# A change to a kernel

A Trainium2 kernel in raw Bass for eight cores. Each change is traced through the code before it is run; then its result is given, and at the end why.

## The reference

~~~python
import jax, jax.numpy as jnp
from jax import lax
import numpy as np
D_MODEL = 1024
BATCH = 8
SEQ = 2048
DEPTH = 2
GRID_W = 64
CTX_LEN = 256
N_HEADS = 8
HEAD_DIM = 64
ATTN_W = N_HEADS * HEAD_DIM
CONV_W = 512
CONV_K = 3
NA_ROWS = 8
NA_COLS = 16
D_FF = 2816
N_EXPERTS = 8
TOP_K = 2
N_DENSE = (DEPTH + 1) // 2
N_MOE = DEPTH // 2
PROJ_W = 3 * ATTN_W + 3 * CONV_W
EPS = 1e-6
NEG_INF = -1e30
kernel_name = "hybrid_natten_shortconv_moe_dit_block"
def rmsnorm(x, g):
    xf = x.astype(jnp.float32)
    y = xf * lax.rsqrt(jnp.mean(xf * xf, axis=-1, keepdims=True) + EPS)
    return y.astype(x.dtype) * g
def modulate(x, g, shift, scale):
    return rmsnorm(x, g) * (1 + scale) + shift
def heads(t):
    return t.reshape(*t.shape[:-1], N_HEADS, HEAD_DIM)
def split_proj(p):
    a, cw = ATTN_W, CONV_W
    q = p[..., :a]
    k = p[..., a:2 * a]
    v = p[..., 2 * a:3 * a]
    bg = p[..., 3 * a:3 * a + cw]
    cg = p[..., 3 * a + cw:3 * a + 2 * cw]
    u = p[..., 3 * a + 2 * cw:]
    return q, k, v, bg, cg, u
def neighbourhood_attention(q, k, v, k_ctx, v_ctx, rpb):
    b, s, h, dh = q.shape
    rows = s // GRID_W
    kh = min(NA_ROWS, rows)
    scale = dh ** -0.5
    q = q.reshape(b, rows, GRID_W, h, dh)
    k = k.reshape(b, rows, GRID_W, h, dh)
    v = v.reshape(b, rows, GRID_W, h, dh)
    r = jnp.arange(rows)
    row_start = jnp.clip(r - kh // 2, 0, rows - kh)
    key_rows = row_start[:, None] + jnp.arange(kh)[None, :]
    k_rows = k[:, key_rows]
    v_rows = v[:, key_rows]
    col = jnp.arange(GRID_W)
    col_start = jnp.clip(col - NA_COLS // 2, 0, GRID_W - NA_COLS)
    in_win = (col[None, :] >= col_start[:, None]) & (col[None, :] < col_start[:, None] + NA_COLS)
    dr = key_rows - r[:, None]
    dc = jnp.clip(col[None, :] - col[:, None], -(NA_COLS - 1), NA_COLS - 1)
    bias = rpb[:, (dr + NA_ROWS - 1)[:, None, :, None], (dc + NA_COLS - 1)[None, :, None, :]]
    s_loc = jnp.einsum('brchd,briwhd->bhrciw', q, k_rows).astype(jnp.float32) * scale + bias[None].astype(jnp.float32)
    s_loc = jnp.where(in_win[:, None, :], s_loc, NEG_INF)
    s_ctx = jnp.einsum('brchd,blhd->bhrcl', q, k_ctx).astype(jnp.float32) * scale
    n_loc = kh * GRID_W
    p = jax.nn.softmax(jnp.concatenate([s_loc.reshape(b, h, rows, GRID_W, n_loc), s_ctx], axis=-1), axis=-1).astype(v.dtype)
    p_loc = p[..., :n_loc].reshape(b, h, rows, GRID_W, kh, GRID_W)
    p_ctx = p[..., n_loc:]
    o = jnp.einsum('bhrciw,briwhd->brchd', p_loc, v_rows) + jnp.einsum('bhrcl,blhd->brchd', p_ctx, v_ctx)
    return o.reshape(b, s, h * dh)
def context_attention(q, k, v):
    b, l, h, dh = q.shape
    s = jnp.einsum('blhd,bmhd->bhlm', q, k).astype(jnp.float32) * (dh ** -0.5)
    p = jax.nn.softmax(s, axis=-1).astype(v.dtype)
    return jnp.einsum('bhlm,bmhd->blhd', p, v).reshape(b, l, h * dh)
def short_conv(u, bg, cg, w_conv):
    s = u.shape[1]
    z = jnp.pad(cg * u, ((0, 0), (CONV_K // 2, CONV_K // 2), (0, 0)))
    y = z[:, 0:s] * w_conv[0]
    for tap in range(1, CONV_K):
        y = y + z[:, tap:tap + s] * w_conv[tap]
    return bg * y
def merge_branches(h, y_attn, y_conv, w_attn_out, w_conv_out, w_gate, b_gate, w_out):
    gates = jax.nn.sigmoid(h @ w_gate + b_gate)
    merged = gates[..., :D_MODEL] * (y_attn @ w_attn_out) + gates[..., D_MODEL:] * (y_conv @ w_conv_out)
    return merged @ w_out
def swiglu(h, wg, wu, wd):
    return (jax.nn.silu(h @ wg) * (h @ wu)) @ wd
def moe_swiglu(h, w_router, w_exp_gate, w_exp_up, w_exp_down):
    logits = (h @ w_router).astype(jnp.float32)
    top_val, top_idx = lax.top_k(logits, TOP_K)
    top_p = jax.nn.softmax(top_val, axis=-1)
    combine = jnp.einsum('...k,...ke->...e', top_p, jax.nn.one_hot(top_idx, N_EXPERTS, dtype=jnp.float32)).astype(h.dtype)
    y = combine[..., 0:1] * swiglu(h, w_exp_gate[0], w_exp_up[0], w_exp_down[0])
    for e in range(1, N_EXPERTS):
        y = y + combine[..., e:e + 1] * swiglu(h, w_exp_gate[e], w_exp_up[e], w_exp_down[e])
    return y
def setup_inputs(seed: int = 0) -> dict:
    key = jax.random.key(seed)
    ks = jax.random.split(key, 26)
    f32 = jnp.float32
    D = D_MODEL
    def nrm(k, shape, scale):
        return jax.random.normal(k, shape, f32) * scale
    return {
        "x": nrm(ks[0], (BATCH, SEQ, D), 1.0),
        "c": nrm(ks[1], (BATCH, D), 1.0),
        "ctx": nrm(ks[2], (BATCH, CTX_LEN, D), 1.0),
        "c_ctx": nrm(ks[3], (D,), 1.0),
        "w_ada": nrm(ks[4], (DEPTH, D, 6 * D), 0.5 * D ** -0.5),
        "b_ada": nrm(ks[5], (DEPTH, 6 * D), 0.02),
        "norm_mix": 1.0 + nrm(ks[6], (DEPTH, D), 0.02),
        "norm_ffn": 1.0 + nrm(ks[7], (DEPTH, D), 0.02),
        "w_in": nrm(ks[8], (DEPTH, D, PROJ_W), D ** -0.5),
        "w_conv": nrm(ks[9], (DEPTH, CONV_K, CONV_W), CONV_K ** -0.5),
        "rpb": nrm(ks[10], (DEPTH, N_HEADS, 2 * NA_ROWS - 1, 2 * NA_COLS - 1), 0.2),
        "w_attn_out": nrm(ks[11], (DEPTH, ATTN_W, D), ATTN_W ** -0.5),
        "w_conv_out": nrm(ks[12], (DEPTH, CONV_W, D), CONV_W ** -0.5),
        "w_gate": nrm(ks[13], (DEPTH, D, 2 * D), D ** -0.5),
        "b_gate": nrm(ks[14], (DEPTH, 2 * D), 0.02),
        "w_out": nrm(ks[15], (DEPTH, D, D), D ** -0.5),
        "w_ffn_gate": nrm(ks[16], (N_DENSE, D, D_FF), D ** -0.5),
        "w_ffn_up": nrm(ks[17], (N_DENSE, D, D_FF), D ** -0.5),
        "w_ffn_down": nrm(ks[18], (N_DENSE, D_FF, D), D_FF ** -0.5),
        "w_router": nrm(ks[19], (N_MOE, D, N_EXPERTS), D ** -0.5),
        "w_exp_gate": nrm(ks[20], (N_MOE, N_EXPERTS, D, D_FF), D ** -0.5),
        "w_exp_up": nrm(ks[21], (N_MOE, N_EXPERTS, D, D_FF), D ** -0.5),
        "w_exp_down": nrm(ks[22], (N_MOE, N_EXPERTS, D_FF, D), D_FF ** -0.5),
        "norm_final": 1.0 + nrm(ks[23], (D,), 0.02),
    }
def reference(x, c, ctx, c_ctx, w_ada, b_ada, norm_mix, norm_ffn, w_in, w_conv, rpb,
              w_attn_out, w_conv_out, w_gate, b_gate, w_out, w_ffn_gate, w_ffn_up, w_ffn_down,
              w_router, w_exp_gate, w_exp_up, w_exp_down, norm_final):
    s_lat = x.shape[1]
    cond_lat = jax.nn.silu(c)
    cond_ctx = jax.nn.silu(c_ctx)
    for l in range(DEPTH):
        last = l == DEPTH - 1
        mod_lat = (cond_lat @ w_ada[l] + b_ada[l])[:, None, :]
        mod_ctx = cond_ctx @ w_ada[l] + b_ada[l]
        sh1, sc1, g1, sh2, sc2, g2 = jnp.split(mod_lat, 6, axis=-1)
        sh1c, sc1c, g1c, sh2c, sc2c, g2c = jnp.split(mod_ctx, 6, axis=-1)
        h = modulate(x, norm_mix[l], sh1, sc1)
        hc = modulate(ctx, norm_mix[l], sh1c, sc1c)
        q, k, v, bg, cg, u = split_proj(h @ w_in[l])
        if last:
            kv_c = hc @ w_in[l][:, ATTN_W:3 * ATTN_W]
            k_c, v_c = kv_c[..., :ATTN_W], kv_c[..., ATTN_W:]
        else:
            q_c, k_c, v_c, bg_c, cg_c, u_c = split_proj(hc @ w_in[l])
        y_attn = neighbourhood_attention(heads(q), heads(k), heads(v), heads(k_c), heads(v_c), rpb[l])
        y_conv = short_conv(u, bg, cg, w_conv[l])
        x = x + g1 * merge_branches(h, y_attn, y_conv, w_attn_out[l], w_conv_out[l], w_gate[l], b_gate[l], w_out[l])
        if not last:
            yc_attn = context_attention(heads(q_c), heads(k_c), heads(v_c))
            yc_conv = short_conv(u_c, bg_c, cg_c, w_conv[l])
            ctx = ctx + g1c * merge_branches(hc, yc_attn, yc_conv, w_attn_out[l], w_conv_out[l], w_gate[l], b_gate[l], w_out[l])
        h = modulate(x, norm_ffn[l], sh2, sc2)
        if not last:
            h = jnp.concatenate([h, modulate(ctx, norm_ffn[l], sh2c, sc2c)], axis=1)
        if l % 2 == 0:
            y = swiglu(h, w_ffn_gate[l // 2], w_ffn_up[l // 2], w_ffn_down[l // 2])
        else:
            y = moe_swiglu(h, w_router[l // 2], w_exp_gate[l // 2], w_exp_up[l // 2], w_exp_down[l // 2])
        x = x + g2 * y[:, :s_lat]
        if not last:
            ctx = ctx + g2c * y[:, s_lat:]
    return rmsnorm(x, norm_final)
~~~

## The kernel

This version passes the check below. Parts that the changes do not touch are left out, as marked.

~~~python
from contextlib import ExitStack
import numpy as np
import concourse.bass as bass
import concourse.mybir as mybir
from concourse.bass_utils import run_bass_kernel_spmd
F32 = mybir.dt.float32
BF16 = mybir.dt.bfloat16
I32 = mybir.dt.int32
AF = mybir.ActivationFunctionType
ALU = mybir.AluOpType
AX = mybir.AxisListType
D = 1024
S_LAT = 2048
L_CTX = 256
T_ALL = S_LAT + L_CTX
# ... lines 16 to 18 left out
TILES = [(0, 512), (512, 512), (1024, 512), (1536, 512), (2048, 256)]
# ... lines 20 to 25 left out
TL_ALL = [0, 1, 2, 3, 4]
class Sig:
    def __init__(self, nc, stack, book, name, step=1):
        self.sem = stack.enter_context(nc.semaphore("s_" + name))
# ... lines 30 to 34 left out
    def tick(self, *key):
        self.n += self.step
        self.new[key] = self.n
        return self.step
# ... lines 39 to 48 left out
    def wait_ge(self, sig, *key):
        v = sig.at(*key)
        if self.seen.get(sig, 0) < v:
            self.e.wait_ge(sig.sem, v)
            self.seen[sig] = v
    def wait_all(self, sig):
        v = sig.total()
        if self.seen.get(sig, 0) < v:
            self.e.wait_ge(sig.sem, v)
            self.seen[sig] = v
# ... lines 59 to 61 left out
ND = 2
# ... lines 63 to 75 left out
        self.lo = 16512
        self.hi = 229344
    def take(self, name, shape, dt, hi=False):
        size = 4 if dt in (F32, I32) else 2
        for d in shape[1:]:
            size *= d
        size = (size + 31) // 32 * 32
        if hi:
            self.hi -= size
            off = self.hi
        else:
            off = self.lo
            self.lo += size
        if self.lo > self.hi:
            raise ValueError(f"sbuf: {name} {self.lo} {self.hi}")
        return self.nc.alloc_sbuf_tensor_at("s_" + name, shape, dt, offset=off)
class Space:
    pass
def v3(t, a):
    return t.rearrange("p (a b) -> p a b", a=a)
# ... lines 96 to 111 left out
def steps(g, n=1):
    for _ in range(n):
        if g is None or next(g, "END") == "END":
            return
def x_ready(e, K, l, n, k, ti):
# ... lines 117 to 123 stand in the diff
    t = pe.e
    def group(bank, n, lhs, rhs, k=8):
        for i in range(k):
            ins = t.matmul(bank[:, :n], lhsT=lhs(i), rhs=rhs(i), start=(i == 0), stop=(i == k - 1))
        return ins
    def norm(l, n, tiles):
        for ti in tiles:
            N = TILES[ti][1]
            for k in range(8):
                if k == 0:
                    pe.wait_ge(K.sd, "free", l, n, ti)
                pe.wait_ge(K.sq, l, n, ti, k)
                t.matmul(K.banks[5][:, :N], lhsT=K.onesb[:], rhs=K.sq_t[k % 2][:, :N], start=(k == 0), stop=(k == 7)).then_inc(
                    K.ss.sem, K.ss.tick(l, n, ti, k))
                yield
            yield
# ... lines 140 to 148 stand in the diff
                ins = t.matmul(K.banks[0][:, o:o + 2], lhsT=slab[:, k, m4 * 128:(m4 + 1) * 128], rhs=K.condS[:, 2 * k:2 * k + 2],
# ... lines 150 to 160 stand in the diff
        for h in range(2):
# ... lines 162 to 168 left out
    def tok_norm(cs):
        for c in cs:
            t0, ti = c * 128, c // 4
# ... lines 172 to 189 left out
    for l in range(2):
        last = l == 1
        tl_q = TL_ALL[:4] if last else TL_ALL
        if last:
# ... lines 194 to 196 left out
                ins = t.matmul(K.banks[0][:, 0:8], lhsT=K.onesf[:], rhs=K.ws_t[:, k * 8:(k + 1) * 8], start=(k == 0), stop=(k == 7))
# ... lines 198 to 205 stand in the diff
        for hp in range(4):
            ring = K.ring_t[l][hp % 2]
            w_q, w_k, w_v = (v3(ring[:, i * 1024:(i + 1) * 1024], 8) for i in range(3))
# ... lines 209 to 211 left out
                pe.wait_ge(K.oev, l, hp - 1, nU - 1)
# ... lines 213 to 225 stand in the diff
                    if g >= 5:
                        pe.wait_ge(*K.proj_freed[(l, hp, g - 5)])
                    if what == "v":
# ... lines 229 to 232 left out
                    else:
                        w = w_q if what == "q" else w_k
                        ins = group(K.banks[b], N, lambda k: w[:, k, :], lambda k: K.hv(k, ti))
                    ins.then_inc(K.proj.sem, K.proj.tick(l, hp, what, ti))
                    K.bank_of[(l, hp, what, ti)] = b
# ... lines 238 to 244 stand in the diff
                    if s >= 2:
                        pe.wait_ge(K.ptc, l, hp, s - 2)
                    for j, (c0, wd, vt) in enumerate(chunks_of(units[s][1])):
                        ins = t.transpose(out=K.ptb[s % 2][0:wd, j * 128:(j + 1) * 128], in_=K.Pb[s % 3][:, c0:c0 + wd], identity=K.identb[:])
# ... lines 249 to 272 left out
                if 0 <= s < nU:
# ... lines 274 to 277 left out
                    for j, (c0, wd, vt) in enumerate(ch):
# ... lines 279 to 288 stand in the diff
            pe.wait_ge(K.ldring[l][j % 2], 4 + j)
            ws = [v3(ring[:, i * 1024:(i + 1) * 1024], 8) for i in range(3)]
            for ti in tl_q:
                N = TILES[ti][1]
                for i, what in enumerate(("b", "c", "u")):
# ... lines 294 to 297 left out
                    ins.then_inc(K.cp.sem, K.cp.tick(l, j, what, ti))
# ... lines 299 to 301 left out
        for hi, hf in enumerate(HALVES[l]):
# ... lines 303 to 313 left out
            for m in range(8):
# ... lines 315 to 319 left out
                for ti in hf:
                    t0, N = TILES[ti]
                    for half in range(2):
# ... lines 323 to 336 left out
                        src = K.yaT[l] if half == 0 else K.ycT[l]
# ... lines 338 to 343 left out
            for gi, (m0, cnt) in enumerate(WO_GROUPS):
# ... lines 345 to 347 left out
                for mm in range(cnt):
                    m2 = m0 + mm
                    for ti in hf:
                        t0, N = TILES[ti]
# ... lines 352 to 370 left out
        for gi, (j0, G) in enumerate(GR):
# ... lines 372 to 376 left out
            for ix in range(6):
                if ix < 5:
                    ti = ix
                    N = TILES[ti][1]
# ... lines 381 to 396 left out
                if ix >= 1:
                    ti = ix - 1
                    N = TILES[ti][1]
                    t0 = TILES[ti][0]
# ... lines 401 to 411 left out
    for _ in tok_norm(range(8, 16)):
# ... lines 413 to 482 left out
def act_program(K, act):
    a = act.e
    hist = []
    def norm(l, n, tiles):
        for ti in tiles:
            t0, N = TILES[ti]
            for k in range(8):
                x_ready(act, K, l, n, k, ti)
                if len(hist) >= 2:
                    act.wait_ge(K.ss, *hist[-2])
                a.activation(out=K.sq_t[k % 2][:, :N], in_=K.xT[:, k, t0:t0 + N], func=AF.Square).then_inc(K.sq.sem, K.sq.tick(l, n, ti, k))
                hist.append((l, n, ti, k))
                yield
            act.wait_ge(K.ss, l, n, ti, 7)
            if K.last_norm:
                K.sd.new[("free", l, n, ti)] = K.sd.n
                act.wait_ge(K.tn, *K.last_norm, 7)
            else:
                K.sd.new[("free", l, n, ti)] = 0
            a.activation(out=K.sd_t[:, :N], in_=K.banks[5][:, :N], func=AF.Ln, bias=K.epst[:], scale=1.0 / D).then_inc(K.sd.sem, K.sd.tick(l, n, ti))
            act.wait_ge(K.sd, l, n, ti)
            a.activation(out=K.rs_t[:, :N], in_=K.sd_t[:, :N], func=AF.Exp, scale=-0.5).then_inc(K.rs.sem, K.rs.tick(l, n, ti))
            K.last_norm = (l, n, ti)
            yield
            if n == 1:
                act.wait_ge(K.mg, 0, 7, ti, 1, "g")
# ... lines 509 to 514 stand in the diff
                    K.h.sem, K.h.tick(l, n, ti, k))
                yield
# ... lines 517 to 541 left out
            a.activation(out=dst[:, h * 512:(h + 1) * 512], in_=K.banks[b0 + h][:, :], func=AF.Copy).then_inc(K.rbev.sem, K.rbev.tick(name, h))
# ... lines 543 to 549 stand in the diff
        if last:
            act.wait_ge(K.cvm)
            act.wait_ge(K.yc, 0, 3)
# ... lines 553 to 565 stand in the diff
                    act.wait_ge(K.proj, l, hp, "q", ti)
                    a.activation(out=K.qT[l][:, t0:t0 + N], in_=K.banks[K.bank_of[(l, hp, "q", ti)]][:, :N], func=AF.Copy, scale=0.125).then_inc(
# ... lines 568 to 570 left out
                a.activation(out=K.Vt[l][:, ti * 4:ti * 4 + n4, :], in_=v3(K.banks[K.bank_of[(l, hp, "v", ti)]][:, :N], n4), func=AF.Copy).then_inc(
                    K.qv.sem, K.qv.tick(l, hp, "v", ti))
            for s in range(-3, nU + 1):
# ... lines 574 to 583 left out
                if 0 <= u < nU:
                    lo = 0 if units[u][1] is not None else 512
# ... lines 586 to 591 left out
        for j in range(4):
            for ti in tl_q:
                t0, N = TILES[ti]
# ... lines 595 to 597 left out
                a.activation(out=K.bgs[l][:, t0:t0 + N], in_=K.banks[K.bank_of[(l, "cv", j, "b", ti)]][:, :N], func=AF.Copy).then_inc(
# ... lines 599 to 606 left out
        for hi, hf in enumerate(HALVES[l]):
# ... lines 608 to 610 left out
            for m in range(8):
                for ti in hf:
                    N = TILES[ti][1]
# ... lines 614 to 633 left out
        for gi, (j0, G) in enumerate(GR):
            for ti in TL_ALL:
                N = TILES[ti][1]
# ... lines 637 to 649 left out
    for _ in tok_norm(range(8, 16)):
# ... lines 651 to 681 left out
    act.wait_all(K.scat)
# ... lines 683 to 695 left out
def dve_program(K, dve):
    v = dve.e
    hist = []
    def norm(l, n, tiles):
        for ti in tiles:
# ... lines 701 to 706 stand in the diff
                if len(hist) >= 2:
                    dve.wait_ge(K.h, *hist[-2])
# ... lines 709 to 726 stand in the diff
                dve.wait_ge(K.rb, name, k - 2)
# ... lines 728 to 730 left out
    def tok_norm(cs):
        for c in cs:
# ... lines 733 to 738 left out
            v.scalar_tensor_tensor(out=K.lg[:, c, :], in0=K.banks[5][:, c * 8:(c + 1) * 8], scalar=rsc, in1=K.cvb_t[:], op0=ALU.mult, op1=ALU.add).then_inc(
# ... lines 740 to 746 left out
            v.tensor_tensor(out=K.htok(c), in0=K.tnw[:, :], in1=K.shbc[:], op=ALU.add).then_inc(K.htk.sem, K.htk.tick(c))
            yield
# ... lines 749 to 766 stand in the diff
            ins.then_inc(K.wp.sem, K.wp.tick())
            K.bank_freed[("abc", 0)] = K.bank_freed[("abc", 1)] = (K.cvb,)
            K.bank_freed[("shbc", 0)] = K.bank_freed[("shbc", 1)] = (K.cvb,)
# ... lines 770 to 777 stand in the diff
            dve.wait_all(K.fd)
# ... lines 779 to 781 left out
        dve.wait_ge(K.ldmask, l)
        for hp in range(4):
            dve.wait_ge(K.ldbias, l, hp)
            if hp > 0:
                dve.wait_ge(K.sc, l, hp - 1, nU - 1)
            for dr in range(15):
                ins = v.tensor_tensor(out=K.biasb[l][:, dr * 64:(dr + 1) * 64], in0=K.biasf[l][:, dr * 64:(dr + 1) * 64], in1=K.maskt[l][:], op=ALU.add)
# ... lines 789 to 794 stand in the diff
                u = s + 2
                if 0 <= u < nU:
                    lo = 0 if units[u][1] is not None else 512
# ... lines 798 to 800 left out
                    v.tensor_reduce(out=K.nmx[u % 3][:], in_=K.S_t[u % 2][:, lo:768], axis=AX.X, op=ALU.max, negate=True).then_inc(K.mx.sem, K.mx.tick(l, hp, u))
# ... lines 802 to 808 left out
                if 0 <= u < nU:
                    lo = 0 if units[u][1] is not None else 512
# ... lines 811 to 813 left out
# ... lines 814 to 821 stand in the diff
                t0, N = TILES[ti]
                dve.wait_ge(K.bc, l, j, "c", ti)
                dve.wait_ge(K.cp, l, j, "u", ti)
                v.tensor_tensor(out=K.zz[l][:, t0:t0 + N], in0=K.t1[ci % 2][:, :N], in1=K.banks[K.bank_of[(l, "cv", j, "u", ti)]][:, :N], op=ALU.mult).then_inc(
                    K.z.sem, K.z.tick(l, j, "u", ti))
                ci += 1
            w0, w1, w2 = (K.vcol(280 + l * 12 + i * 4 + j) for i in range(3))
            dve.wait_ge(K.z, l, j, "u", tl_q[-1])
            ranges = [(0, S_LAT)] if last else [(0, S_LAT), (S_LAT, T_ALL)]
            for (b, e) in ranges:
                z, y = K.zz[l], K.yt[l]
                v.tensor_scalar(out=y[:, b:e], in0=z[:, b:e], scalar1=w1, scalar2=None, op0=ALU.mult).then_inc(K.cvs.sem, K.cvs.tick(l, j, b, 0))
                dve.wait_ge(K.cvs, l, j, b, 0)
                v.scalar_tensor_tensor(out=y[:, b + 1:e], in0=z[:, b:e - 1], scalar=w0, in1=y[:, b + 1:e], op0=ALU.mult, op1=ALU.add).then_inc(
                    K.cvs.sem, K.cvs.tick(l, j, b, 1))
                dve.wait_ge(K.cvs, l, j, b, 1)
                v.scalar_tensor_tensor(out=y[:, b:e - 1], in0=z[:, b + 1:e], scalar=w2, in1=y[:, b:e - 1], op0=ALU.mult, op1=ALU.add).then_inc(
# ... lines 839 to 844 left out
        for hi, hf in enumerate(HALVES[l]):
# ... lines 846 to 851 left out
            for m in range(8):
                for ti in hf:
                    t0, N = TILES[ti]
# ... lines 855 to 860 left out
                    v.tensor_tensor(out=K.mrg[l][:, m, t0 - tb:t0 - tb + N], in0=K.t1[0][:, :N], in1=K.t1[1][:, :N], op=ALU.add).then_inc(K.mr.sem, K.mr.tick(l, m, ti))
                    steps(g5)
            for m2 in range(8):
                for ti in hf:
                    t0, N = TILES[ti]
                    w = 0 if ti < 4 else 1
                    dve.wait_ge(K.wo, l, m2, ti)
                    v.scalar_tensor_tensor(out=K.xT[:, m2, t0:t0 + N], in0=K.banks[K.bank_of[(l, "wo", m2, ti)]][:, :N], scalar=K.modv_t(l, 2, m2, w),
                                           in1=K.xT[:, m2, t0:t0 + N], op0=ALU.mult, op1=ALU.add).then_inc(K.xwo.sem, K.xwo.tick(l, m2, ti))
# ... lines 870 to 877 left out
        def residual(gi, ti):
            t0, N = TILES[ti]
# ... lines 880 to 886 left out
        for gi, (j0, G) in enumerate(GR):
            for ix in range(6):
                if ix < 5:
                    ti = ix
                    t0, N = TILES[ti]
# ... lines 892 to 906 left out
    for _ in tok_norm(range(8, 16)):
# ... lines 908 to 950 left out
    for q in range(4):
        i, c0 = q // 2, (q % 2) * 8
# ... lines 953 to 990 left out
        ins = v.scalar_tensor_tensor(out=wix[:, :, j0:j1], in0=bb.unsqueeze(2).to_broadcast([128, NB, j1 - j0]), scalar=rcv("pio"),
                                     in1=rcv("sio")[:, j0:j1].unsqueeze(1).to_broadcast([128, NB, j1 - j0]), op0=ALU.add, op1=ALU.add)
# ... lines 993 to 998 left out
    def evac(b):
# ... lines 1000 to 1002 left out
        if b >= NY:
            dve.wait_ge(K.scat, b - NY)
# ... lines 1005 to 1023 left out
        v.scalar_tensor_tensor(out=K.obt[c % 8][:], in0=K.xb[c][:], scalar=K.sst[:, 4 + i2:5 + i2], in1=K.shbc[:], op0=ALU.mult, op1=ALU.mult).then_inc(K.ob.sem, K.ob.tick(c))
# ... lines 1025 to 1040 stand in the diff
                pool.wait_ge(K.proj, l, j - 2, "v", 4)
        elif j < 10:
            pool.wait_ge(K.cp, l, j - 6, "u", TL_ALL[-2] if l else 4)
# ... lines 1044 to 1052 left out
        src = j if j < 8 else 8 + (j - 8) % 11
        if src < 16:
            p.dma_start(out=K.ring_t[l][j % 2][:], in_=K.wmix_d[l, src]).then_inc(sig.sem, sig.tick(j))
        else:
            w = 8 * WO_GROUPS[src - 16][1] * 128
            p.dma_start(out=K.ring_t[l][j % 2][:, 0:w], in_=K.wmix_d[l, src][:, 0:w]).then_inc(sig.sem, sig.tick(j))
    def cast(n):
        for i in range(K.ncast, min(K.ncast + n, 2 * NE * NP)):
# ... lines 1061 to 1073 stand in the diff
            ring(l, j)
        if l == 0:
            for m in range(8):
# ... lines 1077 to 1090 stand in the diff
                cast(1)
# ... lines 1092 to 1095 left out
        for job in range(24):
# ... lines 1097 to 1103 left out
            w = 8 * G * 128 if i < 2 else G * 1024
# ... lines 1105 to 1111 stand in the diff
    def rows(b):
        if b >= NHR:
            pool.wait_ge(K.htp, b - NHR)
        p.indirect_dma_start(out=K.hrow[b % NHR][:], out_offset=None, in_=K.hx_d, in_offset=bass.IndirectOffsetOnAxis(ap=K.gidx[:, b:b + 1], axis=0),
                             bounds_check=bnd, oob_is_err=False).then_inc(K.ldh[b % NHR].sem, K.ldh[b % NHR].tick(b))
    def weights(b, i):
# ... lines 1118 to 1122 left out
        sig, prev = K.ldw[loc(i, b)], b - 2 if i < ND else b - 1
        if prev <= 0:
            pool.wait_ge(K.ldw1[loc(i, b)])
        else:
            pool.wait_ge(sig, prev)
        p.indirect_dma_start(out=K.W[loc(i, b)][:], out_offset=None, in_=K.wb_d, in_offset=bass.IndirectOffsetOnAxis(ap=K.widx[:, b * NP + i:b * NP + i + 1], axis=0),
                             bounds_check=bndw, oob_is_err=False).then_inc(sig.sem, sig.tick(b))
    def scatter(b):
        pool.wait_ge(K.eys, b)
        if b > 0:
            pool.wait_ge(K.scat, b - 1)
        else:
            pool.wait_ge(K.rt, "sidx")
        p.indirect_dma_start(out=K.xk_d, out_offset=bass.IndirectOffsetOnAxis(ap=K.sidx[:, b:b + 1], axis=0), in_=K.yst[b % NY][:], in_offset=None,
                             bounds_check=bnd, oob_is_err=True, compute_op=ALU.add).then_inc(K.scat.sem, K.scat.tick(b))
# ... lines 1138 to 1144 left out
    pool.wait_all(K.stz)
# ... lines 1146 to 1157 left out
def first_weights(K, sp, n):
    i = n if n < NP else n - NP
    sp.e.dma_start(out=K.W[n][:], in_=K.wb_d[i * 128:(i + 1) * 128, :]).then_inc(K.ldw1[n].sem, K.ldw1[n].step)
def sp_program(K, sp):
# ... lines 1162 to 1170 stand in the diff
        if l == 1:
# ... lines 1172 to 1179 stand in the diff
                sp.wait_ge(K.bias, l, hp - 1)
            s.dma_start(out=K.biasf[l][:], in_=K.bias_d[l][:, hp * 960:(hp + 1) * 960]).then_inc(K.ldbias.sem, K.ldbias.tick(l, hp))
    def store_h(c):
        sp.wait_ge(K.htk, c)
        s.dma_start(out=K.hx_d[c * 128:(c + 1) * 128, :], in_=K.htok(c)).then_inc(K.ldhx.sem, K.ldhx.tick(c))
    for c in range(16):
        if c == 8:
            sp.wait_all(K.wo)
            sp.wait_all(K.mr)
            sp.wait_all(K.cst)
            for i in range(5):
                first_weights(K, sp, i)
        sp.wait_ge(K.xs, c, 1)
# ... lines 1193 to 1196 left out
    sp.wait_ge(K.xt, 15, 1)
    sp.wait_ge(K.lgm, 15)
    for i in range(5, NP):
        first_weights(K, sp, i)
    sp.wait_ge(K.rt, "end")
    sp.wait_all(K.mapm)
    sp.wait_all(K.ldhx)
    for i in range(NHR - 1):
        sp.wait_ge(K.ldh[i], i)
    for i in range(NP, NP + ND):
        first_weights(K, sp, i)
    sp.wait_all(K.scat)
    for c in range(0, 16, 2):
        s.dma_start(out=K.xb[c][:], in_=K.xk_d[c * 128:(c + 1) * 128, :]).then_inc(K.ldxb[c].sem, K.ldxb[c].tick(c))
    for c in range(16):
        sp.wait_ge(K.ob, c)
        s.dma_start(out=K.out_d[c * 128:(c + 1) * 128, :], in_=K.obt[c % 8][:]).then_inc(K.stout[c % 8].sem, K.stout[c % 8].tick(c))
    for i in range(8):
        sp.wait_all(K.stout[i])
def emit(book):
    nc = bass.Bass("TRN2", target_bir_lowering=False)
    K = Space()
    def din(name, shape):
        return nc.dram_tensor(name, shape, F32, kind="ExternalInput").ap()
    K.xT_d = din("xT", [D, S_LAT])
    K.ctxT_d = din("ctxT", [D, L_CTX])
    K.vecs_d = din("vecs", [128, NV])
    K.ident_d = din("ident", [128, 128])
# ... lines 1225 to 1232 stand in the diff
    K.rc_d = din("rc", [128, NRC])
    K.out_d = nc.dram_tensor("out", [S_LAT, D], F32, kind="ExternalOutput").ap()
    K.wb_d = nc.dram_tensor("wexpb", [NE * NP * 128, 6144], BF16).ap()
    K.hx_d = nc.dram_tensor("htok", [S_LAT, D], BF16).ap()
    K.xk_d = nc.dram_tensor("xtok", [S_LAT + 128, D], F32).ap()
    K.ncast = 0
    K.bank_of, K.proj_freed, K.mg_freed, K.bank_freed, K.zhist, K.mr_hist, K.si_hist, K.last_norm = {}, {}, {}, {}, {}, [], [], None
    with ExitStack() as ctx:
        A = Arena(nc)
        K.xT = A.take("xT", [128, 8, T_ALL], F32, hi=True)
        xoff = A.hi
        K.hT = A.take("hT", [128, 8 * T_ALL], BF16, hi=True)
        hoff = A.hi
        def hv(k, ti):
            t0, N = TILES[ti]
            return K.hT[:, t0 * 8 + k * N:t0 * 8 + (k + 1) * N]
        K.hv = hv
        K.vecs = A.take("vecs", [128, NV], F32)
        K.modsb = A.take("modsb", [128, 192], F32)
        K.amod = A.take("amod", [128, 64], F32)
        K.condS = A.take("condS", [128, 16], BF16)
        K.identf = A.take("identf", [128, 128], F32)
        K.identb = A.take("identb", [128, 128], BF16)
        K.onesb = A.take("onesb", [128, 128], BF16)
        K.onesf = A.take("onesf", [128, 128], F32)
        K.epst = A.take("epst", [128, 1], F32)
        sqoff = A.lo
        K.sqw = A.take("sq", [128, 1024], BF16)
        K.sq_t = [K.sqw[:, i * 512:(i + 1) * 512] for i in range(2)]
        sdrs = A.take("sdrs", [128, 1024], F32)
        K.sd_t, K.rs_t = sdrs[:, 0:512], sdrs[:, 512:1024]
        K.t1w = A.take("t1", [128, 1024], F32)
# ... lines 1265 to 1272 stand in the diff
        K.tnw = A.take("tn", [128, 1024], F32)
        K.tn_t = [K.tnw[:, i * 512:(i + 1) * 512] for i in range(2)]
        ztoff = A.lo
        K.zt = A.take("zt", [128, 256], F32)
        K.xstg = [sdrs, xst1]
        K.mod4 = K.modsb[:].rearrange("p (l i k w) -> p l i k w", l=2, i=6, k=8)
        K.am4 = K.amod[:].rearrange("p (l n k w) -> p l n k w", l=2, n=2, k=8)
# ... lines 1280 to 1285 left out
        K.modv_t, K.av = modv_t, av
        K.vcol = lambda o: K.vecs[:, o:o + 1]
        psbig = ctx.enter_context(nc.psum_tensor("psbig", [128, 3072], F32))
        K.banks = [psbig[:, i * 512:(i + 1) * 512] for i in range(6)]
        K.ptb = [ctx.enter_context(nc.psum_tensor(f"ptb{i}", [128, 1024], BF16)) for i in range(2)]
        K.pxf = [K.ptb[i][:].bitcast(F32) for i in range(2)]
        K.S_t = [psbig[:, i * 1024:i * 1024 + 768] for i in range(2)]
        K.O_t = [psbig[:, 2048 + i * 128:2048 + (i + 1) * 128] for i in range(2)]
        K.accs = [K.banks[4], K.banks[5]]
        K.ring_t, K.yaT, K.qT, K.kT, K.Vt, K.biasf, K.biasb, K.maskt, K.bgs, K.zz, K.yt, K.ycT, K.mrg = ([None, None] for _ in range(13))
# ... lines 1296 to 1351 left out
        K.W = [nc.alloc_sbuf_tensor_at(f"s_w{j}", [128, 6144], BF16, offset=woff[j]) for j in range(NP + ND)]
        K.hrow = [nc.alloc_sbuf_tensor_at(f"s_hr{i}", [128, 1024], BF16, offset=(hrowoff + i * 2048 if i < 2 else x0 + (i - 2) * 2048)) for i in range(NHR)]
# ... lines 1354 to 1356 left out
        K.htok = htok
        K.dg_t = [K.t1w[:, i * 128:(i + 1) * 128] for i in range(2)]
        K.scr = nc.alloc_sbuf_tensor_at("s_scr", [128, 1024], F32, offset=hoff + 32768)
        e8 = lambda x: x.rearrange("p (c e) -> p c e", e=8)
        K.m1, K.m2, K.tt, K.lg2 = [e8(K.scr[:, i * 128:(i + 1) * 128]) for i in range(4)]
        K.ex = [K.scr[:, 512 + i * 16:512 + (i + 1) * 16] for i in range(8)]
        K.em = [K.scr[:, 640 + i * 8:640 + (i + 1) * 8] for i in range(8)]
        K.cmpt = K.scr[:, 768:768 + 128]
        K.mb = K.scr[:, 896:904]
        K.mA = [nc.alloc_sbuf_tensor_at(f"s_ma{i}", [128, 1024], F32, offset=hoff + i * 4096)[:] for i in range(2)]
        K.mR = [nc.alloc_sbuf_tensor_at(f"s_mr{i}", [128, 8, NV3], F32, offset=hoff + 8192 + i * 3744)[:] for i in range(2)]
        K.mG = nc.alloc_sbuf_tensor_at("s_mg", [128, 8, NB + 1], F32, offset=hoff + 8192 + 7488)[:]
        K.Ab, K.Sx, K.Tb = K.sqw[:, 0:128], K.sqw[:, 128:256], K.sqw[:, 256:264]
        K.yst = [sdrs, K.t1w] + [nc.alloc_sbuf_tensor_at(f"s_ys{i}", [128, 1024], F32, offset=hoff + 28672 + i * 4096) for i in range(2)]
        K.hbT = [nc.alloc_sbuf_tensor_at(f"s_hb{i}", [128, 1024], BF16, offset=tnoff + i * 2048) for i in range(2)]
        K.esil = [nc.alloc_sbuf_tensor_at(f"s_sl{i}", [128, 256], F32, offset=r1off + i * 1024) for i in range(3)]
        K.eact = [nc.alloc_sbuf_tensor_at(f"s_ab{i}", [128, 256], BF16, offset=r1off + 3072 + i * 512 if i < 2 else sqoff) for i in range(3)]
        K.eacT = [nc.alloc_sbuf_tensor_at(f"s_at{i}", [128, 256], BF16, offset=sqoff + 512 + i * 512) for i in range(3)]
        K.etb = [K.ptb[0], K.banks[3].bitcast(BF16)]
        K.xb = [nc.alloc_sbuf_tensor_at(f"s_xb{i}", [128, 1024], F32, offset=xoff + i * 4096) for i in range(16)]
        K.obt = [nc.alloc_sbuf_tensor_at(f"s_ob{i}", [128, 1024], F32, offset=base + i * 4096) for i in range(8)]
        def sig(name, step=1):
            return Sig(nc, ctx, book, name, step)
        K.const, K.cond, K.mod0, K.mod1, K.modw, K.modv = (sig(n) for n in ("const", "cond", "mod0", "mod1", "modw", "modv"))
        K.sq, K.ss, K.sd, K.rs, K.tn, K.h = (sig(n) for n in ("sq", "ss", "sd", "rs", "tn", "h"))
        K.proj, K.qv, K.kk, K.bias, K.sc, K.mx, K.exd, K.ri, K.pn, K.tp, K.ptc, K.ov, K.oev, K.pz = (
            sig(n) for n in ("proj", "qv", "kk", "bias", "sc", "mx", "exd", "ri", "pn", "tp", "ptc", "ov", "oev", "pz"))
# ... lines 1384 to 1386 left out
        K.wp, K.cvm, K.cvb, K.dg, K.rb, K.rbev, K.xt, K.xs, K.st, K.lgm, K.lgt, K.tkn, K.htk = (
            sig(n) for n in ("wp", "cvm", "cvb", "dg", "rb", "rbev", "xt", "xs", "st", "lgm", "lgt", "tkn", "htk"))
        K.rt, K.rk, K.e4, K.eg, K.esl, K.eab, K.ed, K.eys, K.ob = (
# ... lines 1390 to 1398 stand in the diff
        K.ldw = [sig(f"ldw{j}", 16) for j in range(NP + ND)]
        K.ldw1 = [sig(f"ldwf{j}", 16) for j in range(16)]
# ... lines 1401 to 1420 left out
def _prep_shared(inp):
    f = lambda a: np.ascontiguousarray(np.asarray(a, np.float32))
    sh = {}
# ... lines 1424 to 1434 left out
    g = g.reshape(2, 4, 2, 15, 64, 64)
    g = g.transpose(0, 2, 4, 1, 3, 5)
    sh["biasT"] = np.ascontiguousarray(g.reshape(2, 128, 4 * 15 * 64))
# ... lines 1438 to 1447 stand in the diff
# ... lines 1448 to 1462 left out
    def slab(w, k):
# ... lines 1464 to 1516 left out
def make_in_maps(inp):
    sh = _prep_shared(inp)
# ... lines 1519 to 1534 left out
~~~

## The check

Each version is built for the chip and then run in the instruction-level simulator with its race detector on. The run must end, and the outputs must be finite and agree with the reference within bounds. A version can fail by a data race, a semaphore race, a deadlock, NaN or inf, wrong values, a read of memory that it has not written, or a refusal by the build. The simulator fills memory that was never written with NaN and refuses most reads of bytes that still belong to an earlier tile.

## Change 1, to the kernel above

~~~diff
--- before.py
+++ after.py
@@ -117,7 +117,7 @@
     if n == 1:
         e.wait_ge(K.xwo, l, k, ti)
     elif l == 0:
-        e.wait_all(K.ldx)
+        e.wait_all(K.ldx[ti])
     else:
         e.wait_ge(K.xff, len(GR) - 1, k, ti)
 def pe_program(K, pe):
@@ -140,9 +140,9 @@
             for k in range(8):
                 yield
     pe.wait_ge(K.cond)
-    for cb in range(12):
-        pe.wait_ge(K.ldada[cb % 3], cb)
-        slab = v3(K.ada_t[cb % 3][:], 8)
+    for cb in range(4):
+        pe.wait_ge(K.ldada[cb], cb)
+        slab = v3(K.ada_t[cb][:], 8)
         for m4 in range(4):
             o = (cb * 4 + m4) * 2
             for k in range(8):
@@ -150,11 +150,12 @@
                                start=(k == 0), stop=(k == 7))
         ins.then_inc(K.mod0.sem, K.mod0.tick(cb))
     def mod1():
-        for m in range(48):
+        for m in range(80):
             pe.wait_ge(K.ldada1[m % 8], m)
             slab = v3(K.ada1_t[m % 8][:], 8)
             for k in range(8):
-                ins = t.matmul(K.banks[5][:, 2 * m:2 * m + 2], lhsT=slab[:, k, :], rhs=K.condS[:, 2 * k:2 * k + 2], start=(k == 0), stop=(k == 7))
+                o = 96 + 2 * m if m < 32 else 2 * (m - 32)
+                ins = t.matmul(K.banks[5][:, o:o + 2], lhsT=slab[:, k, :], rhs=K.condS[:, 2 * k:2 * k + 2], start=(k == 0), stop=(k == 7))
             ins.then_inc(K.mod1.sem, K.mod1.tick(m))
             yield
     def row_bcast(name, b0):
@@ -198,8 +199,8 @@
             ins.then_inc(K.cvm.sem, K.cvm.tick())
             row_bcast("abc", 1)
             row_bcast("shbc", 3)
-        for _ in norm(l, 0, TL_ALL):
-            pass
+        gn = norm(l, 0, TL_ALL)
+        steps(gn, 17)
         units = units_of(l)
         nU = len(units)
         g1 = mod1() if l == 0 else None
@@ -213,13 +214,15 @@
             elif last:
                 pe.wait_ge(K.rbev, "shbc", 1)
             else:
-                pe.wait_ge(K.modv, 0)
+                pe.wait_ge(K.modv, 0, "a")
             g = 0
             for ti in TL_ALL:
                 N = TILES[ti][1]
                 for k in range(8):
                     pe.wait_ge(K.h, l, 0, ti, k)
-                for what in ("q", "k", "v"):
+                for wi, what in enumerate(("q", "k", "v")):
+                    if hp == 0:
+                        steps(gn, (3, 3, 11)[wi])
                     if what == "q" and ti not in tl_q:
                         continue
                     b = g % 5
@@ -238,7 +241,7 @@
                     K.proj_freed[(l, hp, g)] = (K.qv, l, hp, what, ti) if what != "k" else (K.kk, l, hp, ti)
                     g += 1
             for s in range(-3, nU + 1):
-                if s % 3 == 0:
+                if s % 2 == 0:
                     steps(g1)
                 if 0 <= s < nU:
                     pe.wait_ge(K.pn, l, hp, s)
@@ -279,10 +282,10 @@
                         ins = t.matmul(K.O_t[s % 2], lhsT=K.Vt[l][0:wd, vt, :], rhs=K.PTs[s % 2][0:wd, j * 128:(j + 1) * 128],
                                        start=(j == 0), stop=(j == len(ch) - 1), skip_group_check=True)
                     ins.then_inc(K.ov.sem, K.ov.tick(l, hp, s))
-        steps(g1, 48)
+        steps(g1, 80)
         pe.wait_ge(K.oev, l, 3, nU - 1)
         if l == 0:
-            pe.wait_ge(K.modv, 1)
+            pe.wait_ge(K.modv, 1, "a")
         g = 0
         for j in range(4):
             ring = K.ring_t[l][j % 2]
@@ -509,6 +512,7 @@
             elif l == 1:
                 act.wait_ge(K.fg, NJ - 1, ti, "u")
             w = 0 if ti < 4 else 1
+            act.wait_ge(K.modv, *((0, "a") if (l, n) == (0, 0) else (1, "a")))
             for k in range(8):
                 act.wait_ge(K.tn, l, n, ti, k)
                 a.activation(out=K.hv(k, ti), in_=K.tn_t[k % 2][:, :N], func=AF.Identity, scale=K.av(l, n, k, w), bias=K.modv_t(l, 3 * n, k, w)).then_inc(
@@ -543,7 +547,6 @@
     act.wait_ge(K.ldvec)
     a.activation(out=K.condS[:], in_=K.vecs[:, 0:16], func=AF.Silu).then_inc(K.cond.sem, K.cond.tick())
     act.wait_ge(K.const, 2)
-    act.wait_ge(K.modv, 0)
     for l in range(2):
         last = l == 1
         tl_q = TL_ALL[:4] if last else TL_ALL
@@ -553,13 +556,15 @@
             a.activation(out=K.cvb_t[:], in_=K.banks[0][:, 0:8], func=AF.Copy).then_inc(K.cvb.sem, K.cvb.tick())
             row_bcast("abc", K.abc, 1)
             row_bcast("shbc", K.shbc, 3)
-        for _ in norm(l, 0, TL_ALL):
-            pass
+        gn = norm(l, 0, TL_ALL)
+        steps(gn, 17)
         units = units_of(l)
         nU = len(units)
         for hp in range(4):
             for ti in TL_ALL:
                 t0, N = TILES[ti]
+                if hp == 0:
+                    steps(gn, 17)
                 if hp > 0:
                     act.wait_ge(K.ov, l, hp - 1, nU - 1)
                 if ti in tl_q:
@@ -701,6 +706,9 @@
             t0, N = TILES[ti]
             for k in range(9):
                 yield
+            if (l, n, ti) == (0, 0, 0):
+                dve.wait_ge(K.mod0, 3)
+                mod_finish(0, "a", K.banks[0][:, 0:32], 0, 32, (0,))
             for k in range(8):
                 x_ready(dve, K, l, n, k, ti)
                 dve.wait_ge(K.rs, l, n, ti)
@@ -709,18 +717,15 @@
                 v.tensor_tensor(out=K.tn_t[k % 2][:, :N], in0=K.xT[:, k, t0:t0 + N], in1=K.rs_t[:, :N], op=ALU.mult).then_inc(K.tn.sem, K.tn.tick(l, n, ti, k))
                 hist.append((l, n, ti, k))
                 yield
-    def mod_finish(l, bank):
-        v.tensor_tensor(out=K.modsb[:, l * 96:(l + 1) * 96], in0=bank[:, 0:96], in1=K.vecs[:, 16 + l * 96:16 + (l + 1) * 96], op=ALU.add).then_inc(
-            K.modw.sem, K.modw.tick(l))
-        dve.wait_ge(K.modw, l)
-        for n in range(2):
+    def mod_finish(l, part, src, c0, c1, norms):
+        v.tensor_tensor(out=K.modsb[:, l * 96 + c0:l * 96 + c1], in0=src, in1=K.vecs[:, 16 + l * 96 + c0:16 + l * 96 + c1], op=ALU.add).then_inc(
+            K.modw.sem, K.modw.tick(l, part))
+        dve.wait_ge(K.modw, l, part)
+        for n in norms:
             no = (208 if n == 0 else 224) + l * 8
             for w in range(2):
                 ins = v.scalar_tensor_tensor(out=K.am4[:, l, n, :, w], in0=K.mod4[:, l, 1 + 3 * n, :, w], scalar=1.0, in1=K.vecs[:, no:no + 8], op0=ALU.add, op1=ALU.mult)
-                if (n, w) != (1, 1):
-                    ins.then_inc(K.modw.sem, K.modw.tick(l, n, w))
-                else:
-                    ins.then_inc(K.modv.sem, K.modv.tick(l))
+        ins.then_inc(K.modv.sem, K.modv.tick(l, part))
     def row_bcast(name, col):
         for k in range(8):
             if k >= 2:
@@ -749,18 +754,15 @@
     v.memset(K.onesb[:], 1.0).then_inc(K.const.sem, K.const.tick(0))
     v.memset(K.onesf[:], 1.0).then_inc(K.const.sem, K.const.tick(1))
     v.memset(K.epst[:], 1e-6).then_inc(K.const.sem, K.const.tick(2))
+    v.memset(K.zt[:], 0.0).then_inc(K.const.sem, K.const.tick(3))
     dve.wait_ge(K.ldvec)
-    dve.wait_ge(K.mod0, 11)
-    v.memset(K.zt[:], 0.0).then_inc(K.const.sem, K.const.tick(3))
-    mod_finish(0, K.banks[0])
-    dve.wait_ge(K.modv, 0)
     for l in range(2):
         last = l == 1
         tl_q = TL_ALL[:4] if last else TL_ALL
         if last:
             dve.wait_all(K.ldwr)
             dve.wait_all(K.stz)
-            dve.wait_ge(K.modv, 1)
+            dve.wait_ge(K.modv, 1, "a")
             for k in range(8):
                 v.tensor_scalar(out=K.wp_t[:, k * 8:(k + 1) * 8], in0=K.wr_t[:, k * 8:(k + 1) * 8], scalar1=K.av(1, 1, k, 0), scalar2=None, op0=ALU.mult)
                 ins = v.tensor_scalar(out=K.ws_t[:, k * 8:(k + 1) * 8], in0=K.wr_t[:, k * 8:(k + 1) * 8], scalar1=K.modv_t(1, 3, k, 0), scalar2=None, op0=ALU.mult)
@@ -770,8 +772,8 @@
             dve.wait_ge(K.ldidf)
             row_bcast("abc", lambda k: K.av(1, 1, k, 0))
             row_bcast("shbc", lambda k: K.modv_t(1, 3, k, 0))
-        for _ in norm(l, 0, TL_ALL):
-            pass
+        gn = norm(l, 0, TL_ALL)
+        steps(gn, 17)
         units = units_of(l)
         nU = len(units)
         if last:
@@ -789,6 +791,8 @@
             ins.then_inc(K.bias.sem, K.bias.tick(l, hp))
             for ti in TL_ALL:
                 t0, N = TILES[ti]
+                if hp == 0:
+                    steps(gn, 17)
                 dve.wait_ge(K.proj, l, hp, "k", ti)
                 v.tensor_copy(out=K.kT[l][:, t0:t0 + N], in_=K.banks[K.bank_of[(l, hp, "k", ti)]][:, :N]).then_inc(K.kk.sem, K.kk.tick(l, hp, ti))
             for s in range(-3, nU + 1):
@@ -814,8 +818,10 @@
                     v.tensor_scalar(out=K.Pb[u % 3][:, 64 + lo:832], in0=K.Pb[u % 3][:, 64 + lo:832], scalar1=K.rinv[u % 3][:], scalar2=None, op0=ALU.mult).then_inc(
                         K.pn.sem, K.pn.tick(l, hp, u))
         if l == 0:
-            dve.wait_ge(K.mod1, 47)
-            mod_finish(1, K.banks[5])
+            dve.wait_ge(K.mod1, 79)
+            mod_finish(0, "b", K.banks[5][:, 96:160], 32, 96, (1,))
+            mod_finish(1, "a", K.banks[5][:, 0:96], 0, 96, (0, 1))
+            dve.wait_ge(K.modv, 1, "a")
         ci = 0
         for j in range(4):
             for ti in tl_q:
@@ -1025,16 +1031,12 @@
 def pool_program(K, pool):
     p = pool.e
     p.dma_start(out=K.identb[:], in_=K.ident_d).then_inc(K.ldidb.sem, K.ldidb.tick())
-    for cb in range(12):
-        if cb >= 3:
-            pool.wait_ge(K.mod0, cb - 3)
-        p.dma_start(out=K.ada_t[cb % 3][:], in_=K.wada_d[0, cb]).then_inc(K.ldada[cb % 3].sem, K.ldada[cb % 3].tick(cb))
+    for cb in range(4):
+        p.dma_start(out=K.ada_t[cb][:], in_=K.wada_d[cb]).then_inc(K.ldada[cb].sem, K.ldada[cb].tick(cb))
     def ring(l, j):
         sig = K.ldring[l][j % 2]
         if j in (0, 1):
-            if l == 0:
-                pool.wait_ge(K.modv, 0)
-            else:
+            if l == 1:
                 pool.wait_all(K.fd)
         elif j <= 5:
             if j - 2 < 4:
@@ -1061,13 +1063,11 @@
             p.dma_start(out=K.wb_d[i * 64:(i + 1) * 64, :], in_=K.wexp_d[i * 64:(i + 1) * 64, :]).then_inc(K.cst.sem, K.cst.tick(i))
             K.ncast = i + 1
     def slab1(m):
-        if m >= 48:
+        if m >= 80:
             return
         sig = K.ldada1[m % 8]
         if m >= 8:
             pool.wait_ge(K.mod1, m - 8)
-        else:
-            pool.wait_ge(K.modv, 0)
         p.dma_start(out=K.ada1_t[m % 8][:], in_=K.wada1_d[m]).then_inc(sig.sem, sig.tick(m))
     for l in range(2):
         for j in range(2):
@@ -1077,14 +1077,14 @@
                 slab1(m)
             for hp in range(4):
                 ring(0, hp + 2)
-                for m in range(12):
-                    slab1(12 * hp + 8 + m)
-                    if m % 3:
+                for m in range(20):
+                    slab1(20 * hp + 8 + m)
+                    if m % 2:
                         cast(1)
         else:
             for j in range(2, 6):
                 ring(l, j)
-                cast(11)
+                cast(15)
         for j in range(6, 30):
             ring(l, j)
             if l == 1 or j < 27:
@@ -1105,7 +1105,7 @@
             sig = K.ldff[job % 6]
             p.dma_start(out=K.ff_t[job % 6][:, 0:w], in_=K.wffn_d[gi, i][:, 0:w]).then_inc(sig.sem, sig.tick(job))
             if job >= 8:
-                cast(4 if job < 20 else 2)
+                cast(2)
         p.dma_start(out=K.ust_t[:], in_=K.rc_d[:, NRCS:NRC]).then_inc(K.ldust.sem, K.ldust.tick())
     bnd = p.to_reg(S_LAT + 127)
     bndw = p.to_reg(NE * NP * 128 - 1)
@@ -1162,9 +1162,10 @@
     s = sp.e
     s.dma_start(out=K.vecs[:], in_=K.vecs_d).then_inc(K.ldvec.sem, K.ldvec.tick())
     s.dma_start(out=K.identf[:], in_=K.ident_d).then_inc(K.ldidf.sem, K.ldidf.tick())
-    for k in range(8):
-        s.dma_start(out=K.xT[:, k, 0:S_LAT], in_=K.xT_d[k * 128:(k + 1) * 128, :]).then_inc(K.ldx.sem, K.ldx.tick(k, 0))
-        s.dma_start(out=K.xT[:, k, S_LAT:T_ALL], in_=K.ctxT_d[k * 128:(k + 1) * 128, :]).then_inc(K.ldx.sem, K.ldx.tick(k, 1))
+    for ti, (t0, N) in enumerate(TILES):
+        for k in range(8):
+            src = K.xT_d[k * 128:(k + 1) * 128, t0:t0 + N] if ti < 4 else K.ctxT_d[k * 128:(k + 1) * 128, :]
+            s.dma_start(out=K.xT[:, k, t0:t0 + N], in_=src).then_inc(K.ldx[ti].sem, K.ldx[ti].tick(k))
     sp.wait_ge(K.const, 3)
     s.dma_start(out=K.xk_d[S_LAT:S_LAT + 128, :].rearrange("p (a b) -> p a b", a=4), in_=K.zt[:].unsqueeze(1).to_broadcast([128, 4, 256])).then_inc(K.stz.sem, K.stz.tick())
     for l in range(2):
@@ -1172,8 +1173,6 @@
             sp.wait_all(K.fd)
             s.dma_start(out=K.wr_t[:], in_=K.wr_d).then_inc(K.ldwr.sem, K.ldwr.tick())
             s.dma_start(out=K.rc_t[:], in_=K.rc_d[:, 0:NRCS]).then_inc(K.ldrc.sem, K.ldrc.tick())
-        else:
-            sp.wait_ge(K.modv, 0)
         s.dma_start(out=K.maskt[l][:], in_=K.mask_d[:, 0:64]).then_inc(K.ldmask.sem, K.ldmask.tick(l))
         for hp in range(4):
             if hp > 0:
@@ -1225,8 +1224,8 @@
     K.mask_d = din("mask", [128, 15 * 64])
     K.bias_d = din("biasT", [2, 128, 4 * 15 * 64])
     K.wr_d = din("wr", [128, 64])
-    K.wada_d = din("wada", [2, 12, 128, 4096])
-    K.wada1_d = din("wadaL1", [48, 128, 1024])
+    K.wada_d = din("wada", [4, 128, 4096])
+    K.wada1_d = din("wadaL1", [80, 128, 1024])
     K.wmix_d = din("wmix", [2, 19, 128, 3072])
     K.wffn_d = din("wffn", [8, 3, 128, 3072])
     K.wexp_d = din("wexp", [NE * NP * 128, 6144])
@@ -1265,8 +1264,7 @@
         K.t1 = [K.t1w[:, i * 512:(i + 1) * 512] for i in range(2)]
         K.lg = A.take("lg", [128, 16, 8], F32)
         lo0 = A.lo
-        K.ada_t = [A.take(f"wada{i}", [128, 4096], BF16) for i in range(3)]
-        A.lo = lo0
+        K.ada_t = [nc.alloc_sbuf_tensor_at(f"s_wada{i}", [128, 4096], BF16, offset=hoff + i * 8192) for i in range(4)]
         r1off = A.lo
         xst1 = A.take("xst1", [128, 1024], F32)
         tnoff = A.lo
@@ -1390,9 +1388,10 @@
             sig(n) for n in ("rt", "rk", "e4", "eg", "esl", "eab", "ed", "eys", "ob"))
         K.rmap, K.mapm, K.htp, K.hbc, K.etp, K.ecp = (sig(n) for n in ("rmap", "mapm", "htp", "hbc", "etp", "ecp"))
         K.cst, K.ldhx = (sig(n, 16) for n in ("cst", "ldhx"))
-        K.ldvec, K.ldidf, K.ldidb, K.ldx, K.stz, K.ldwr, K.ldrc, K.ldust, K.ldmask, K.ldbias, K.scat = (
-            sig(n, 16) for n in ("ldvec", "ldidf", "ldidb", "ldx", "stz", "ldwr", "ldrc", "ldust", "ldmask", "ldbias", "scat"))
-        K.ldada = [sig(f"ldada{i}", 16) for i in range(3)]
+        K.ldvec, K.ldidf, K.ldidb, K.stz, K.ldwr, K.ldrc, K.ldust, K.ldmask, K.ldbias, K.scat = (
+            sig(n, 16) for n in ("ldvec", "ldidf", "ldidb", "stz", "ldwr", "ldrc", "ldust", "ldmask", "ldbias", "scat"))
+        K.ldada = [sig(f"ldada{i}", 16) for i in range(4)]
+        K.ldx = [sig(f"ldx{i}", 16) for i in range(5)]
         K.ldada1 = [sig(f"ldadb{i}", 16) for i in range(8)]
         K.ldring = [[sig(f"ldring{l}{i}", 16) for i in range(2)] for l in range(2)]
         K.ldff = [sig(f"ldff{i}", 16) for i in range(6)]
@@ -1438,10 +1437,10 @@
     wr = f(inp["w_router"])[0]
     sh["wr"] = np.ascontiguousarray(wr.reshape(8, 128, 8).transpose(1, 0, 2).reshape(128, 64))
     wa = f(inp["w_ada"])
-    wa = wa.reshape(2, 8, 128, 12, 512).transpose(0, 3, 2, 1, 4)
-    sh["wada"] = np.ascontiguousarray(wa.reshape(2, 12, 128, 4096))
-    wa1 = f(inp["w_ada"])[1].reshape(8, 128, 48, 128).transpose(2, 1, 0, 3)
-    sh["wadaL1"] = np.ascontiguousarray(wa1.reshape(48, 128, 1024))
+    w0 = wa[0].reshape(8, 128, 12, 512).transpose(2, 1, 0, 3)
+    sh["wada"] = np.ascontiguousarray(w0[:4].reshape(4, 128, 4096))
+    w1 = np.concatenate([wa[0][:, 2048:], wa[1]], axis=1).reshape(8, 128, 80, 128).transpose(2, 1, 0, 3)
+    sh["wadaL1"] = np.ascontiguousarray(w1.reshape(80, 128, 1024))
     rc = np.zeros((128, NRC), np.float32)
     def put(n, v):
         o, w = RC[n]
~~~

### Trace

1. Hunks in order.
- `x_ready`: waits on `K.ldx[ti]`.
- PE mod0: 4 slabs instead of 12, bank 0 columns 0 to 31.
- `mod1`: 80 slabs, bank 5 columns 96 to 159, then 0 to 95.
- PE, ACT, DVE: `norm(l, 0, …)` becomes generator `gn`, 17 steps first, the rest inside the `hp == 0` projections.
- PE: `steps(g1)` on even `s`, then 80 at the end; keys of `K.modv` become (l, part).
- ACT: `modv` wait moves into `norm`.
- DVE: `mod_finish` is split into parts 0a, 0b and 1a; `zt` memset moves earlier.
- Pool: 4 unblocked slab loads, waits removed, cast counts changed.
- SP: x loaded by tile; `modv` wait removed.
- `ada_t` moves onto `hT`; semaphore lists and host layouts change.

2. Generator lengths. Does 17 equal one tile on each engine? PE: 8 yields in the k loop, one, then `for k in range(8): yield`, 17. ACT: 8 squares, one after Exp, 8 for `h`, 17. DVE: 9, then 8 for `tn`, 17. PE's in-loop split (3, 3, 11) sums to 17. The initial 17 plus four rounds cover five tiles, and a fifth round meets the end, which `steps` accepts. In layer 1 tile 4 the `steps` precede `continue`, so nothing is skipped.

3. Can the interleave deadlock? First trip, ti=0: PE has tile 0's `h`, issues square sums 0 to 2 of tile 1, projects q, sums 3 to 5, projects k, sums 6 and 7, projects v. ACT does all of tile 1's norm before evacuating q and v of tile 0. DVE does tile 1's `tn` before copying k of tile 0. With g<5 no bank wait stands in the way.
 Middle trip, ti=2: q has g=6 and waits for g=1, k of tile 0; DVE copied that before tile 2's norm. k has g=7 and waits for g=2, v of tile 0; ACT evacuated it before tile 2's norm. v has g=8 and waits for g=3, q of tile 1; ACT evacuates it before tile 3's norm. Tile 3's sums 0 to 7 therefore need nothing that is queued behind tile 3's norm.
 Last trip, ti=4: no norm remains. In layer 1 q is absent there and k, v take g=12, 13, waiting on g=7, 8, both older. No cycle arises.

4. Bank 5 under `norm` and `mod1`. PE's tile 4 projection waits for `K.h, l, 0, 4, k`, which follows ACT's Ln of bank 5. `mod1` steps only begin in the later `s` loop, so the Ln read is over. Projections use `g % 5`, banks 0 to 4; `S_t` is in banks 0 to 3 and `O_t` in bank 4. The open sum group in bank 5 is interleaved with groups in other banks; the Trainium skill's PSUM page says `first_mm` clears only the output's own bank, so the sums survive.

5. Bank 0 and `mod0`. Could q of tile 0 overwrite columns 0:32 before they are read? PE's hp 0 waits `K.modv, 0, "a"`, ticked after DVE's `mod_finish` read. DVE waits `K.mod0, 3` first, and PE issues mod0 ahead of its norm, so both sides advance. The closure calls `mod_finish` only once `gn` runs, after its definition.

6. The ada overlay. Four slabs take 4 × 8192 = 32768 bytes at `hoff`; `hT` holds 8 × 2304 × 2 = 36864. The first `h` write overwrites slab bytes. ACT's `act.wait_ge(K.modv, …(0, "a"))` sits before the k loop; that tick follows `mod0` 3, and PE matmuls complete in program order, so all slab reads have ended. The old overlay at `lo0` over `xst1`, `tn`, `zt` no longer exists, which explains the removed waits on `ring` and `zt`. The address of `ada1_t` is left out; its loads already ran throughout attention, and its slab reuse keeps `pool.wait_ge(K.mod1, m - 8)`.

7. Modulation columns. Part 0a gives i=0,1 (columns 0:32); `am4` for n=0 reads i=1. Part 0b: m<32 loads weight columns 2048+128m, whose result belongs at modsb 32+2m; bank column 96+2m is copied by `[:, 96:160]` to 32:96. n=1 reads i=4, at 64:80. Part 1a: m from 32 to 79 lands at 0 to 95. Ticks come out 0a=1, 0b=2, 1a=3, so ACT's wait for 1a in the second norm also covers 0b. In each part the last `ins` carries the tick; VectorE is strict FIFO, and the sums of `modsb` are waited by `K.modw` first. DVE's own later reads of gates follow `dve.wait_ge(K.modv, 1, "a")`.

8. Pool against PE. Units appear to be one grid row for two heads, hence 32 plus 4 context in layer 0; s runs −3 to 36, with 20 even values per hp, 80 in all. `units_of` is unseen, but `steps(g1, 80)` takes any remainder. Pool at hp issues slabs 20hp+8 to 20hp+27, guarded at 80, needing mod1 up to 20hp+19 before the next ring. PE reaches mod1 19 in hp 0, before ring 3 is needed at hp 3. PE in hp 1 uses slabs up to 39, and Pool has issued up to 47 after `proj` of hp 1, already done. Last: slabs up to 79 need mod1 71, supplied during hp 3 or the tail steps.

9. Casts. Before: 4×8 + 4×11 + 12×4 + 4×2 = 132. After: 4×10 + 4×15 + 16×2 = 132. The same number is issued along with the unchanged hidden calls, so the total is unaffected.

10. x loads. Eight DMAs share `ldx[ti]`, and `wait_all` asks the full 128, so no partial count can satisfy it. Each engine waits for its tile before reading; DVE has waited for every tile before `wo` writes `xT`.

11. Layer 1. ACT writes `qT[1]` while later norms are pending, but only after `proj`, which PE issues behind all FFN matmuls. Writing `hT` still waits on `K.fg`. DVE's mask and bias work stays behind `dve.wait_all(K.fd)`. `rbev` still gates banks 1 to 4.

12. Host layouts: `w0` becomes (12,128,8,512), first four kept; `w1` has 4096+6144 = 10240 = 80×128 columns, giving (80,128,1024). Both agree with `din`. `wada_d[cb]` is [128, 4096] as the tile. Five semaphores are added net; the total cannot be formed from the printed lines.

13. `zt` memset and `const` 3: ticks keep their order 0 to 3, and SP's `const, 3` wait precedes the store.

14. No fault was found. The riskiest new access is ACT's `h` write over the slabs in `hT`, closed by the `K.modv` (0, "a") wait; next is the norm interleave, closed by bank waits that reach one or two tiles back, to evacuations queued before the norm being interleaved. The remaining risk is in unprinted addresses. The forecast is a pass.

Verdict before the run: it passes the check (chance of passing: 87 in 100).

### Result

The version passed the check. It also gave the right result on a Trainium2 chip.

## Why change 1 passed

A near version produced NaN or inf:

~~~text
NonfiniteError: wexpb has 393216 nan elements, 50% of the runs that the gather moves
~~~

From that version to this one:

~~~diff
--- before.py
+++ after.py
@@ -1085,5 +1085,5 @@
             for j in range(2, 6):
                 ring(l, j)
-                cast(14)
+                cast(15)
         for j in range(6, 30):
             ring(l, j)
~~~

The easiest place to break was the count of expert-weight casts. Each `cast` step copies 64 rows of 6144 elements into `wb_d` (`wexpb`), and the `min(K.ncast + n, 2 * NE * NP)` cap makes surplus calls harmless. A shortfall leaves rows never written.

The change moves these calls about. Before it, the calls in the lines that change came to 32 + 44 + 48 + 8 = 132. Now they are 4×10 beside the slabs, 4×15 from `cast(15)` and 16×2 from `cast(2)`, again 132. The `cast(2)` line gives up 24 calls; the slab loop adds 8 and `cast(15)` adds 16.

The near version has `cast(14)`, so 128 from the same lines. Its message counts 393216 NaN elements, which is 64×6144, exactly one cast, and 50% of a 128-row gather. At least one cast was therefore missing. If the missing casts are the last ones, half a gather means an odd shortfall: one or three of the four removed calls. So 132 leaves a surplus of at most three. The unchanged `cast(1)` under `if l == 1 or j < 27:` adds 21 + 24 = 45 calls to every version; any calls in the lines left out and the values of `NE` and `NP` are not printed.

No semaphore catches this: `sp.wait_all(K.cst)` waits only for the casts that were ticked. The rule comes from the code and the message: every row the gather reads must be written first.

The trace in hindsight. Step 9 decided it: 132 `cast` calls in the changed lines before and 132 after, recounted and right. It did not say that `sp.wait_all(K.cst)` cannot notice a shortfall, and step 14 named the `h` write over the slabs as the riskiest access instead of the cast count.

Step 9 speaks of the unchanged calls only as hidden, while the `cast(1)` under `if l == 1 or j < 27:` is printed and was left out of its count. Step 8 rested on an inferred 36 units, and step 9 on any further `cast` calls in the lines left out being unchanged. Steps 6 and 14 left the unprinted overlay addresses open, `ada1_t` among them; the pass in the simulator, and the right result on the chip, settle that these loads do no harm here.

To carry over. When a change moves background copies between loops, recount the total of all calls against the rows read later, since a wait for all issued copies does not show that enough were issued.
